# A change to a kernel

A Trainium2 kernel in raw Bass. Each change is traced through the code before it is run; then its result is given, and at the end why.

## The inputs

From the reference program:

~~~python
D_MODEL = 1024
BATCH = 1
SEQ = 256
DEPTH = 1
D_MIX = D_MODEL
CONV_WIDTH = D_MIX // 2
CONV_GROUPS = 8
CONV_K = 3
GLA_WIDTH = D_MIX - CONV_WIDTH
GLA_HEADS = 4
GLA_DV = GLA_WIDTH // GLA_HEADS
GLA_DK = GLA_DV // 2
GLA_RANK = 16
GLA_NORMALIZER = 16.0
GLA_CHUNK = 64
N_EXPERTS = 32
TOP_K = 4
D_FF = D_MODEL
SWIGLU_LIMIT = 7.0
SWIGLU_ALPHA = 1.702
MOE_BLOCK = 256
RMS_EPS = 1e-5
D_IN = 3 * CONV_WIDTH + 2 * GLA_HEADS * GLA_DK + 2 * GLA_WIDTH + GLA_RANK
kernel_name = "hybrid_conv_gla_moe_block"
_drawn_inputs = setup_inputs
def setup_inputs(seed: int = 0) -> dict:
    key = jax.random.key(seed)
    ks = jax.random.split(key, 17)
    f32 = jnp.float32
    def nrm(k, shape, scale):
        return jax.random.normal(k, shape, f32) * scale
    return {
        "x": nrm(ks[0], (BATCH, SEQ, D_MODEL), 1.0),
        "norm_mix_g": 1.0 + nrm(ks[1], (DEPTH, D_MODEL), 0.02),
        "w_in": nrm(ks[2], (DEPTH, D_MODEL, D_IN), D_MODEL ** -0.5),
        "conv_w": nrm(ks[3], (DEPTH, CONV_K, CONV_WIDTH), CONV_K ** -0.5),
        "w_gk_up": nrm(ks[4], (DEPTH, GLA_RANK, GLA_HEADS * GLA_DK), GLA_RANK ** -0.5),
        "b_gk_up": nrm(ks[5], (DEPTH, GLA_HEADS * GLA_DK), 0.1),
        "gla_norm_g": 1.0 + nrm(ks[6], (DEPTH, GLA_DV), 0.02),
        "w_out": nrm(ks[7], (DEPTH, D_MIX, D_MODEL), D_MIX ** -0.5),
        "norm_ffn_g": 1.0 + nrm(ks[8], (DEPTH, D_MODEL), 0.02),
        "w_router": nrm(ks[9], (DEPTH, D_MODEL, N_EXPERTS), D_MODEL ** -0.5),
        "b_router": nrm(ks[10], (DEPTH, N_EXPERTS), 0.01),
        "w_gate_up": nrm(ks[11], (DEPTH, N_EXPERTS, D_MODEL, 2 * D_FF), D_MODEL ** -0.5),
        "b_gate_up": nrm(ks[12], (DEPTH, N_EXPERTS, 2 * D_FF), 0.02),
        "w_down": nrm(ks[13], (DEPTH, N_EXPERTS, D_FF, D_MODEL), D_FF ** -0.5),
        "b_down": nrm(ks[14], (DEPTH, N_EXPERTS, D_MODEL), 0.02),
        "norm_final_g": 1.0 + nrm(ks[15], (D_MODEL,), 0.02),
    }
def setup_inputs(seed=0):
    import zlib
    import numpy as np
    out = dict(_drawn_inputs(seed))
    spreads = {}
    factors = {'gla_norm_g': 3.248,
     'b_router': 2.917,
     'b_gate_up': 6.225,
     'b_down': 7.204,
     'norm_final_g': 2.868}
    for name, (base, spread) in spreads.items():
        noise = np.random.default_rng([zlib.crc32(name.encode()), seed]).standard_normal(out[name].shape)
        drawn = base * np.exp(spread * noise) if base else spread * noise
        out[name] = jnp.asarray(drawn.astype(out[name].dtype))
    for name, factor in factors.items():
        out[name] = (out[name] * factor).astype(out[name].dtype)
    return out
~~~

## The kernel

This version passes the check below. Parts that the changes do not touch are left out, as marked.

~~~python
import numpy as np
import concourse.bass as bass
from concourse import mybir
from contextlib import ExitStack
P = 128
D = 1024
T = 256
TT = T // P
KT = D // P
CONV = 512
CT = CONV // P
TAPS = 3
# ... lines 13 to 15 left out
PAIRS = HEADS // 2
CH = 64
# ... lines 18 to 21 left out
E = 32
# ... lines 23 to 26 left out
EPS = 1e-5
# ... lines 28 to 31 left out
SPLITS = P // E
# ... lines 33 to 35 left out
FIRST_KS = ((0, 1), (1, 2), (2, 4), (4, KT))
GPAD = 64
CHUNK = 4096
SLOT_BYTES = 4 * CHUNK
RING = 12
BIG = 3.0e38
MIX_CHUNKS = 8
MIX_SLOTS = 6
# ... lines 44 to 49 stand in the diff
ORDER = (FREE, 2, 3, 4, 5, 6, 7, 8, 9, 0, 1, 10)
IN_PARTS = {10: 2, 12: 4, 13: 2, 14: 2, 15: 2, 16: 2, 17: 2}
QUARTER = 256
BY_K = CHUNK // KT
# ... lines 54 to 62 left out
def mix_slot(m):
    return m % MIX_SLOTS
# ... lines 65 to 68 left out
LOAD_ORDER = load_order()
# ... lines 70 to 79 left out
        self.first, self.odd = first, odd
# ... lines 81 to 92 left out
    for g, (it, j) in enumerate(LOAD_ORDER):
# ... lines 94 to 108 left out
def build(nc, x, x_cols, cols_in, w_qk, w_in, w_gk_down, w_gk_up, w_out, w_router, b_router, w_expert, b_gate_up, w_down_last, b_down, norm_final_g, out):
# ... lines 110 to 119 left out
    with ctx:
        def sem(name):
            return ctx.enter_context(nc.semaphore(name))
        def at(name, shape, offset, dt=f32):
            return nc.alloc_sbuf_tensor_at(name, shape, dt, offset=LOW + offset)
# ... lines 125 to 136 left out
        ring = [ring_pair[ORDER.index(i) // 2][:, ORDER.index(i) % 2 * CHUNK:(ORDER.index(i) % 2 + 1) * CHUNK] for i in range(RING)]
        xs = at("x_sb", [P, TT, D], 0)
        y_t = at("y_t", [P, KT, T], 8192)
# ... lines 140 to 143 left out
        gates4 = at("gates4", [P, TT, SPLITS, E], 8192 + 2048)
        act, gu_b = row((("act", [P, F // P, SLOTS], f32), ("gu_b", [P, 2, 4, SLOTS], f32)), 16384, 20480)
        (p_t, bdn, gates_t, bias_t, ident, ones, before, slot1, gates, rank1, chosen, table,
         cols, ss, ss3, rest, root, var, lnv, rstd, tmp2, eps_c, one_c, n_items, cnt, more, block_c, boff_c, exp_c, place, extra1,
         hot, n_f, lmax, four, ngt, ssh, minus_half) = row((
             ("p_t", [P, T], f32), ("bdn", [P, HALF], f32), ("gates_t", [P, TT, P], f32),
             ("bias_t", [P, 2, F // P, E], f32), ("ident", [P, P], f32),
# ... lines 151 to 157 stand in the diff
             ("hot", [E, BLOCKS - 1, EXTRA], f32), ("n_f", [1, BLOCKS - 1], f32),
             ("lmax", [P, TT, 8], f32), ("four", [P, TT, 8], f32), ("ngt", [P, TT], f32), ("ssh", [P, 2, TT], f32), ("minus_half", [P, 1], f32)), 20480, KEPT)
        before_at = 20480 + 4 * 1024 + 2048 + 2 * 512
        table_at = before_at + 2 * 512 + 3 * 256
        g8 = at("g8", [KT, P], before_at)
        table_f = at("table_f", [1, 2 * TABLE], table_at)
        br_bc = at("br_bc", [P, E], before_at + 2 * 512)
        h2 = at("h2", [P, TT, KT, P], 16384)
# ... lines 166 to 172 stand in the diff
            ("reset", [P, PAIRS * NCH, CH], f32), ("wgk", [P, KT, QUAD], f32), ("gkl", [P, T], f32)),
            slot_at(6), slot_end(6))
# ... lines 175 to 178 left out
        h_sums = at("h_sums", [P, 4, 4, P], slot_at(6))
# ... lines 180 to 189 left out
        junk = at("junk", [P, D], slot_at(9))
# ... lines 191 to 194 left out
        y_sums = at("y_sums", [P, 2, 4, P], slot_at(10) + 4 * (GPAD + KT * T))
# ... lines 196 to 209 left out
        bank = [ctx.enter_context(nc.psum_tensor(f"bank{i}", [P, 512], f32)) for i in range(4)]
# ... lines 211 to 222 left out
        s_slot = [sem(f"slot{i}_loaded") for i in range(RING)]
# ... lines 224 to 229 left out
        s_ss = sem("squares_summed")
        s_rest = sem("known_squares_ready")
# ... lines 232 to 238 left out
        s_tr = sem("transposed")
        s_trA = sem("transposed_kept_act")
        s_trD = sem("transposed_kept_dve")
# ... lines 242 to 247 left out
        s_prod = sem("block_product_ready")
# ... lines 249 to 271 left out
        s_sil = sem("silu_ready")
        s_ygla = sem("y_gla_ready")
# ... lines 274 to 281 stand in the diff
        s_lg = sem("logits_ready")
        s_lgk = sem("logits_less_max")
# ... lines 284 to 331 left out
        s_slot1x = sem("slot_table_ready")
        s_out = sem("out_stored")
# ... lines 334 to 340 stand in the diff
        def chunk_view(c, k):
            return ring[mix_slot(c)][:, :].rearrange("p (k n) -> p k n", k=k)
        def w_block(c, m, half):
# ... lines 344 to 358 stand in the diff
        block = ctx.enter_context(nc.Block())
        @block.sync
        def _(sp):
            for i, (k0, k1) in enumerate(FIRST_KS):
                c = slice(GPAD + k0 * T if i else 0, GPAD + k1 * T)
                src = x_cols[P * c.start:P * c.stop].rearrange("(p n) -> p n", p=P)
                sp.dma_start(g_h[:, c], src).then_inc(s_xc[i], 16)
            sp.dma_start(wgk[:, :, :], w_gk_down.rearrange("p (k r) -> p k r", k=KT)).then_inc(s_small, 16)
            sp.dma_start(wgu[:, :, :], w_gk_up.rearrange("r (a p) -> r a p", p=P)).then_inc(s_small, 16)
            for t in range(TT):
                sp.dma_start(xs[:, t, :], x_v[:, t, :]).then_inc(s_x[t], 16)
            for c in range(1, MIX_CHUNKS):
                if c == MIX_SLOTS:
                    sp.dma_start(ring[FREE][:, :], w_expert[0, 0][:, 0:CHUNK]).then_inc(s_slot[FREE], 16)
                if c >= MIX_SLOTS:
                    sp.wait_ge(s_pj, PROJ.index((c - MIX_SLOTS, 1)) + 1)
                src = w_in[c - 1] if c < WO else w_out[c - WO]
                if c == VV:
                    h = slice(0, CHUNK // 2)
                    sp.dma_start(ring[mix_slot(VV)][:, h], src[:, h]).then_inc(s_v0, 16)
                    h = slice(CHUNK // 2, CHUNK)
                    sp.dma_start(ring[mix_slot(VV)][:, h], src[:, h]).then_inc(s_slot[mix_slot(VV)], 16)
                    continue
                sp.dma_start(ring[mix_slot(c)][:, :], src).then_inc(s_slot[mix_slot(c)], 16)
            def load(it, j, e, c=slice(0, CHUNK)):
                at_c = slice(j % 2 * CHUNK + c.start, j % 2 * CHUNK + c.stop)
                if isinstance(e, int):
                    src = w_expert[e, j // 2][:, at_c]
                else:
                    src = w_expert[ds(e, 1), j // 2, :, at_c].rearrange("e p n -> p (e n)")
                sp.dma_start(ring[expert_slot(it, j)][:, c], src).then_inc(s_slot[expert_slot(it, j)], 16)
            def load_loop():
                with sp.Fori(LOOP_FROM, LOOP_TO, 2) as first:
                    for odd in range(2):
                        for i in range(ITEM_CHUNKS // 2):
                            sp.wait_ge(s_used, first * ITEM_CHUNKS + (odd * ITEM_CHUNKS + 2 * i + 1 - RING + 1))
                            sp.dma_start(ring_pair[odd * ITEM_CHUNKS // 2 + i][:, :],
# ... lines 396 to 406 stand in the diff
                if it in PAIRED:
                    if g == LOOP_FROM * ITEM_CHUNKS:
                        load_loop()
                    continue
                if g > 0:
                    if g < 5:
                        sp.wait_ge(s_prod, PRODUCTS * g)
                    elif g == 5:
                        sp.wait_ge(s_quad, QUADS * len(BLOCKED))
                    elif g == 6:
                        sp.wait_ge(s_o, 2)
                    elif g == 7:
                        sp.wait_ge(s_o, 2)
                    elif g == 8:
                        sp.wait_ge(s_ygla, 2)
                        sp.wait_ge(s_quad, QUADS * len(BLOCKED))
# ... lines 423 to 440 stand in the diff
                            else:
                                sp.wait_ge(s_half, g - RING)
                            load(it, j, it, slice(p * CHUNK // parts, (p + 1) * CHUNK // parts))
                    elif (it, j) in PIECES:
                        ends = PIECES[it, j]
                        for p in range(len(ends) - 1):
                            c = slice(ends[p], ends[p + 1])
                            at_c = slice(j % 2 * CHUNK + ends[p], j % 2 * CHUNK + ends[p + 1])
                            src = w_down_last[j - 4][:, c] if (it, j // 4) == (E - 1, 1) else w_expert[it, j // 2][:, at_c]
                            sp.dma_start(ring[expert_slot(it, j)][:, c], src).then_inc(s_piece[it, j][p], 16)
# ... lines 451 to 462 left out
            sp.dma_start(out_v[:, 0, HALF:D], y_out[:, 0, HALF:D]).then_inc(s_out, 16)
            sp.wait_ge(s_fin1, 1)
            sp.dma_start(out_v[:, 0, 0:HALF], y_out[:, 0, 0:HALF]).then_inc(s_out, 16)
            sp.wait_ge(s_fin, 2)
            sp.wait_ge(s_fin1, 2)
            sp.dma_start(out_v[:, 1, 0:HALF], y_out[:, 1, 0:HALF]).then_inc(s_out, 16)
            sp.wait_ge(s_fin, 3)
            sp.wait_ge(s_fin1, 3)
            sp.dma_start(out_v[:, 1, HALF:D], y_out[:, 1, HALF:D]).then_inc(s_out, 16)
# ... lines 472 to 475 left out
            def link(ins):
                steps[0] += 1
                ins.then_inc(s_pool, 1)
                pool.wait_ge(s_pool, steps[0])
# ... lines 480 to 520 left out
        def _(act_e):
            act_e.preload_act_table_set("natural_log_exp_and_others")
            for i, (k0, k1) in enumerate(FIRST_KS):
                c = slice(k0 * HALF, k1 * HALF)
                src = w_qk[P * c.start:P * c.stop].rearrange("(p n) -> p n", p=P)
# ... lines 526 to 528 left out
            def square_sum(t, junk):
                act_e.activation(junk, xs[:, t, :], ACT.Square, accum_out=ss[:, t:t + 1]).then_inc(s_ss, 1)
            roots = [0]
            def rsqrt(t, total, plus):
                roots[0] += 1
                c = slice(t, t + 1)
                act_e.activation(lnv[:, c], total, ACT.Ln, scale=1.0 / D, bias=plus).then_inc(s_lv, 1)
                act_e.wait_ge(s_lv, roots[0])
                act_e.activation(root[:, c], lnv[:, c], ACT.Exp, scale=-0.5).then_inc(s_rs, 1)
# ... lines 538 to 546 left out
            def keep_v(n):
                i = PROJ[n][1]
                act_e.wait_ge(s_pj, n + 1)
                act_e.activation(v_row[:, i, :], bank[n % 4][:, :], ACT.Copy, scale=rstd[:, i:i + 1]).then_inc(s_pk, 1)
# ... lines 551 to 562 left out
            def keep_part(c, p, product, src):
                act_e.wait_ge(s_prod, PRODUCTS * c + product)
                act_e.copy(parts_of[:, p, :, :], src).then_inc(s_part, 1)
# ... lines 566 to 577 left out
            for i in range(2):
                act_e.wait_ge(s_o, i + 1)
                act_e.activation(o_sq[:, 2 * i:2 * i + 2, :], bank[(7, 4)[i]][:, :].rearrange("p (a t) -> p a t", a=2),
                                 ACT.Square).then_inc(s_osq, 1)
            keep_parts(2)
            for i in range(2):
                act_e.wait_ge(s_ms, i + 1)
                o = o_r[:, 2 * i:2 * i + 2, :]
                act_e.activation(o, bank[5 + i][:, :].rearrange("p (a t) -> p a t", a=2), ACT.Ln,
                                 scale=1.0 / DV, bias=eps_c[:, 0:1]).then_inc(s_ol, 1)
# ... lines 588 to 590 left out
            def keep_x2(turned, t, k0, k1, src_bank):
                act_e.wait_ge(s_tr, turned)
# ... lines 593 to 619 stand in the diff
                act_e.wait_ge(s_xg, 1)
                act_e.copy(x_row[:, f * 256:(f + 1) * 256], bank[3][:, f * 256:(f + 1) * 256]).then_inc((s_xr_a, s_xr)[f], 1)
# ... lines 622 to 662 left out
            def squares(h, t, done, junk):
                c = slice(h * QUARTER, (h + 1) * QUARTER)
                act_e.activation(junk, y2[t][:, :, c], ACT.Square,
                                 accum_out=ssh[:, h, t:t + 1]).then_inc(done, 1)
# ... lines 667 to 709 left out
        def _(dve):
            steps = [0]
            def link(ins):
                steps[0] += 1
                ins.then_inc(s_dve, 1)
                dve.wait_ge(s_dve, steps[0])
            made = [0]
            def rstd_of(t, total, plus):
                c = slice(t, t + 1)
                dve.tensor_scalar(var[:, c], total, -0.5 / D, plus, ALU.mult, ALU.add).then_inc(s_rstd, 1)
                dve.wait_ge(s_rs, made[0] // 3 + 1)
                dve.wait_ge(s_rstd, made[0] + 1)
                dve.scalar_tensor_tensor(out=tmp2[:, c], in0=root[:, c], scalar=root[:, c], in1=var[:, c],
                                         op0=ALU.mult, op1=ALU.mult).then_inc(s_rstd, 1)
                dve.wait_ge(s_rstd, made[0] + 2)
                dve.scalar_tensor_tensor(out=rstd[:, c], in0=tmp2[:, c], scalar=1.5, in1=root[:, c],
                                         op0=ALU.add, op1=ALU.mult).then_inc(s_rstd, 1)
                dve.wait_ge(s_rstd, made[0] + 3)
                made[0] += 3
# ... lines 729 to 770 left out
            def quadrant(c, m, t, product, src, part):
                dst = quad_of((g_t, u_t, u_pad[:, :, TAPS - 1:], y_t)[c], m, t)
# ... lines 773 to 839 left out
            def keep_scores(b):
                dve.wait_ge(s_sc, b + 1)
                src = bank[5 + b][:, :].rearrange("p (a t c) -> p t a c", a=PAIRS, t=TT)
# ... lines 843 to 845 left out
            for n in range(NCH - 1):
                dve.wait_ge(s_kv, n + 1)
                kv = bank[(6, 7, 4)[n]][:, :].rearrange("p (a b v) -> p a b v", a=PAIRS, b=2)
                for b in range(2):
# ... lines 850 to 852 left out
                    else:
                        for a in range(PAIRS):
                            last = (n + 1) * CH - 1
# ... lines 856 to 868 left out
            dve.scalar_tensor_tensor(out=sil[:, :, :], in0=sil[:, :, :], scalar=cols[:, COL_GLA:COL_GLA + 1], in1=g_t[:, :, :],
                                     op0=ALU.mult, op1=ALU.mult).then_inc(s_sil, 1)
# ... lines 871 to 874 left out
            def convolve(i):
                for j in range(TAPS):
                    for c in range(2 * i, 2 * i + 2):
                        w = cols[:, COL_CONV + j * CT + c:COL_CONV + j * CT + c + 1]
                        src = u_pad[:, c, j:j + T]
                        if j == 0:
                            ins = dve.tensor_scalar(conv[:, c, :], src, w, None, ALU.mult)
                        else:
                            ins = dve.scalar_tensor_tensor(out=conv[:, c, :], in0=src, scalar=w, in1=conv[:, c, :],
                                                           op0=ALU.mult, op1=ALU.add)
                    link(ins)
            dve.wait_ge(s_late, 16 * 2)
            dve.tensor_tensor(wr_g[:, :, :], wr[:, :, :],
                              cols[:, COL_FFN:COL_FFN + KT].rearrange("p (k a) -> p k a", a=1).broadcast_to([P, KT, E]),
# ... lines 889 to 902 stand in the diff
            convolve(1)
            quad_12(2)
# ... lines 905 to 909 left out
            for i in range(2):
                r = slice(2 * i, 2 * i + 2)
                dve.wait_ge(s_or, i + 1)
                link(dve.tensor_tensor(o_r[:, r, :], bank[(7, 4)[i]][:, :].rearrange("p (a t) -> p a t", a=2),
                                       o_r[:, r, :], ALU.mult))
                dve.tensor_tensor(y_t[:, CT + i:KT:2, :], o_r[:, r, :], sil[:, i:HEADS:2, :],
                                  ALU.mult).then_inc(s_ygla, 1)
            dve.wait_ge(s_ygla, 2)
            dve.tensor_tensor(y_sums[:, 0, :, :], y_block(0, 1), y_block(0, 0), ALU.subtract).then_inc(s_ys, 1)
            quad_11(3)
# ... lines 920 to 969 stand in the diff
                dve.wait_ge(s_rk, t + 1)
                link(dve.scalar_tensor_tensor(out=rank1[:, t, :], in0=bank[5][:, t * E:(t + 1) * E], scalar=1.0,
                                              in1=chosen[:, t, :], op0=ALU.add, op1=ALU.mult))
# ... lines 973 to 997 stand in the diff
            dve.sem_inc(s_lgk, 1)
            dve.wait_ge(s_le, 1)
            link(dve.tensor_tensor(ex[:, :, :], ex[:, :, :], chosen[:, :, :], ALU.mult))
            link(dve.tensor_reduce(ngt[:, :], ex[:, :, :], AX.X, ALU.add))
            link(dve.reciprocal(ngt[:, :], ngt[:, :]))
            dve.tensor_tensor(gates[:, :, :], ex[:, :, :],
                              ngt[:, :].rearrange("p (t a) -> p t a", a=1).broadcast_to([P, TT, E]), ALU.mult).then_inc(s_gtk, 1)
# ... lines 1005 to 1014 left out
            def keep_turned(it):
                dve.wait_ge(s_xT, it + 1)
                g = cols[:, COL_FFN:COL_FFN + KT].rearrange("p (a f s) -> p a f s", a=2, s=1)
                dve.tensor_tensor(x_t_of(it)[:, :, :].rearrange("p (a f) s -> p a f s", a=2),
                                  bank[3][:, :].rearrange("p (f a s) -> p a f s", f=4, a=2),
                                  g.broadcast_to([P, 2, 4, SLOTS]), ALU.mult).then_inc(s_xt, 1)
            dve.tensor_copy(gates4[:, :, :, :], gates[:, :, :].rearrange("p t (a e) -> p t a e", a=1)
                            .broadcast_to([P, TT, SPLITS, E])).then_inc(s_gtk, 1)
            for i in range(2):
                dve.wait_ge((s_xT_a, s_xT)[i], 1)
                f = slice(2 * i, 2 * i + 2)
                dve.tensor_tensor(x_t[:, :, :].rearrange("p (a f) s -> p a f s", a=2)[:, :, f, :],
                                  bank[(2, 4)[i]][:, 0:256].rearrange("p (f a s) -> p a f s", f=2, a=2),
                                  cols[:, COL_FFN:COL_FFN + KT].rearrange("p (a f s) -> p a f s", a=2, s=1)[:, :, f, :]
                                  .broadcast_to([P, 2, 2, SLOTS]), ALU.mult).then_inc((s_xt_a, s_xt)[i], 1)
# ... lines 1030 to 1036 left out
            def place_extras():
                dve.wait_ge(s_pref, 1)
                link(dve.tensor_reduce(n_f[0:1, 0:1], bank[3][0:1, 64:64 + BLOCKS - 1], AX.X, ALU.add))
                dve.tensor_scalar(n_items[0:1, 0:1], n_f[0:1, 0:1], float(E), None, ALU.add).then_inc(s_items, 1)
# ... lines 1041 to 1144 left out
            for nn in range(2):
                c0 = nn * HALF + QUARTER
# ... lines 1147 to 1149 left out
        def _(pe):
            mm = nc.tensor.matmul
# ... lines 1152 to 1181 left out
            def project_blocked(c):
                quads, parts, sums = QUADS * c, PARTS * c, SUMS * c
# ... lines 1184 to 1268 left out
            for b in range(2):
# ... lines 1270 to 1272 left out
                for a in range(PAIRS):
                    for t in range(TT):
                        for c in range(2):
                            c0 = (a * TT + t) * P + c * CH
# ... lines 1277 to 1282 left out
            for b in range(2):
                for a in range(PAIRS):
                    for t in range(TT):
                        h = 2 * a + b
                        c0 = a * T + t * P
                        mm(bank[(7, 4)[b]][:, c0:c0 + P], v_row[:, t, h * DV:(h + 1) * DV], sc[:, t, h, :],
                           start=a == 0 and t == 0, stop=False, skip_group_check=True)
            for a in range(PAIRS):
                for n in range(1, NCH):
                    for b in range(2):
                        r = slice(DK * b, DK * (b + 1))
                        c0 = a * T + n * CH
# ... lines 1295 to 1299 left out
            for i in range(2):
                pe.wait_ge(s_osq, i + 1)
                mm(bank[5 + i][:, :], ones[:, :], o_sq[:, 2 * i:2 * i + 2, :].rearrange("p a t -> p (a t)"),
                   start=True, stop=True).then_inc(s_ms, 1)
            project_blocked(3)
            pe.wait_ge(s_ygla, 2)
# ... lines 1306 to 1355 stand in the diff
                    for c in range(SPLITS):
                        k = i * SPLITS + c
                        ins = mm(bank[4][c * E:(c + 1) * E, P:2 * P], wr_g[:, k, :], h2[:, 0, k, :],
                                 start=i == 0, stop=i == KT // SPLITS - 1)
                ins.then_inc(s_parts, 1)
            def sum_parts():
                pe.wait_ge(s_partk, 1)
                mm(bank[4][:, 0:E], parts_sb[:, :], ident4[:, :], start=True, stop=True).then_inc(s_lg, 1)
            def gather(ts=range(TT)):
                for t in ts:
                    for a in range(2):
                        ins = mm(bank[3][a * SLOTS:(a + 1) * SLOTS, :], p_row[:, t, :], xs[:, t, a * HALF:(a + 1) * HALF],
# ... lines 1368 to 1408 stand in the diff
            pe.wait_ge(s_cho, 2)
            mm(bank[5][:, E:2 * E], before[:, :], chosen[:, 1, :], start=False, stop=True).then_inc(s_rk, 1)
            for t in range(TT):
                ins = mm(bank[7][0:E, 256:257], chosen[:, t, :], ones[:, 0:1], start=t == 0, stop=t == TT - 1)
            ins.then_inc(s_cnt, 1)
            idle(1)
# ... lines 1415 to 1436 left out
            def count_extras():
# ... lines 1438 to 1440 left out
                mm(bank[3][0:1, 64:64 + nb], ones[0:E, 0:1], more[:, :], start=True, stop=True).then_inc(s_pref, 1)
# ... lines 1442 to 1515 left out
            def scatter(it):
                pe.wait_ge(s_z, number(it) + 1)
                first = isinstance(it, int) and it == 0
# ... lines 1519 to 1656 left out
def _lay_out(inputs):
# ... lines 1658 to 1665 left out
    first = [np.concatenate([g_mix, columns[:, 0:FIRST_KS[0][1] * T]], axis=1)]
# ... lines 1667 to 1678 left out
    last = np.asarray(inputs["w_down"])[0, E - 1].reshape(KT, P, 2, 2, QUARTER)
# ... lines 1680 to 1703 left out
~~~

## The check

Each version is built for the chip and then run in the instruction-level simulator with its race detector on. The run must end, and the outputs must be finite and agree with the reference within bounds. A version can fail by a data race, a semaphore race, a deadlock, NaN or inf, wrong values, a read of memory that it has not written, or a refusal by the build. The simulator fills memory that was never written with NaN and refuses most reads of bytes that still belong to an earlier tile.

## Change 1, to the kernel above

~~~diff
--- before.py
+++ after.py
@@ -44,6 +44,7 @@
 QK, VV, GG, UU, CC, BB, WO = range(7)
 BLOCKED = (GG, UU, CC, BB)
 PRODUCTS, SUMS, PARTS, QUADS = 7, 4, 4, 4
+FIRST, SECOND = PRODUCTS * len(BLOCKED), PRODUCTS * (len(BLOCKED) + 1)
 ITEM_CHUNKS = 6
 HALF = 512
 FREE = 11
@@ -151,7 +152,7 @@
              ("ones", [P, P], f32), ("before", [P, P], f32), ("slot1", [P, P], f32), ("gates", [P, TT, E], f32),
              ("rank1", [P, TT, E], f32), ("chosen", [P, TT, E], f32), ("table", [1, 2 * TABLE], i32),
              ("cols", [P, NCOLS], f32), ("ss", [P, TT], f32),
-             ("ss3", [P, 3], f32), ("rest", [P, 2], f32), ("root", [P, TT], f32), ("var", [P, TT], f32), ("lnv", [P, TT], f32), ("rstd", [P, TT], f32), ("tmp2", [P, TT], f32),
+             ("ss3", [P, 5], f32), ("rest", [P, 4], f32), ("root", [P, TT], f32), ("var", [P, TT], f32), ("lnv", [P, TT], f32), ("rstd", [P, TT], f32), ("tmp2", [P, TT], f32),
              ("eps_c", [P, 1], f32), ("one_c", [P, 1], f32), ("n_items", [1, 2], i32), ("cnt", [E, 1], f32),
              ("more", [E, BLOCKS - 1], f32), ("block_c", [E, BLOCKS - 1], f32), ("boff_c", [E, BLOCKS - 1], f32),
              ("exp_c", [E, 1], f32), ("place", [E, BLOCKS - 1], f32), ("extra1", [E, EXTRA], f32),
@@ -166,7 +167,7 @@
         wr_g, parts_sb, ident4 = row((
             ("wr_g", [P, KT, E], f32), ("parts_sb", [P, P], f32), ("ident4", [P, E], f32)), 24576, 26624)
         lg, left, ex = row((("lg", [P, TT, E], f32), ("left", [P, TT, E], f32), ("ex", [P, TT, E], f32)), 18432, 20480)
-        out_sum = at("out_sum", [P, 4, 2 * P], 16384)
+        out_sums = [at(f"out_sum{n}", [P, 4, 2 * P], 16384 + 4096 * n) for n in range(2)]
         gk, la, lb, e_neg, e_rem, k_rem, reset, wgk, gkl = row((
             ("gk", [P, PAIRS, T], f32), ("la", [P, PAIRS, T], f32), ("lb", [P, PAIRS, T], f32),
             ("e_neg", [P, PAIRS, T], f32), ("e_rem", [P, PAIRS, T], f32), ("k_rem", [P, PAIRS, T], f32),
@@ -274,8 +275,8 @@
         s_ys = sem("y_sum_ready")
         s_wsum = sem("out_weight_sum_ready")
         s_xo = sem("out_product_added")
-        s_op = sem("out_projected")
-        s_x2 = sem("x2_ready")
+        s_x2 = sem("second_out_product_added")
+        s_wsum2 = sem("second_out_weight_sum_ready")
         s_parts = sem("partial_logits_ready")
         s_partk = sem("partial_logits_kept")
         s_id4 = sem("stacked_identity_ready")
@@ -334,7 +335,6 @@
         s_dve = sem("dve_step")
         s_pool = sem("pool_step")
         PROJ = [(QK, 0), (QK, 1), ("gk", 0), (VV, 0), (VV, 1)]
-        OUT_BANK = (1, 2, 7)
         TURN_BANK = ((0, 3), (5, 6))
         def two_tiles(n):
             return bank[n % 4][:, :].rearrange("p (a t) -> p a t", a=2)
@@ -344,15 +344,15 @@
             return chunk_view(BLOCKED[c], KT)[:, 4 * half:4 * half + 4, 2 * P * m:2 * P * (m + 1)]
         def h_block(half, t):
             return h_t[:, 4 * half:4 * half + 4, t * P:(t + 1) * P]
-        def out_block(m, half):
+        def out_block(n, m, half):
             k = slice(0, CT) if half else slice(CT, KT)
-            return ring[mix_slot(WO)][:, :].rearrange("p (q k c) -> p q k c", q=2, k=KT)[:, m, k, :]
+            return ring[mix_slot(WO + n)][:, :].rearrange("p (q k c) -> p q k c", q=2, k=KT)[:, m, k, :]
         def y_block(half, t):
             k = slice(0, CT) if half else slice(CT, KT)
             return y_t[:, k, t * P:(t + 1) * P]
         def quad_of(x, m, t):
             return x[:, 2 * m:2 * m + 2, t * P:(t + 1) * P]
-        out_a, out_b, out_c, out_d = (bank[i][:, 0:2 * P] for i in (5, 6, 7, 4))
+        out_a, out_b, out_c, out_d = ([bank[i][:, 0:2 * P] for i in banks] for banks in ((5, 1), (6, 4), (7, 7), (4, 2)))
         acc_a, acc_b, acc_c, acc_d = (bank[i][:, 0:2 * P].rearrange("p (a t) -> p a t", a=2) for i in (1, 2, 3, 0))
         def weights(it, j):
             return ring[expert_slot(it, j)][:, :].rearrange("p (k a n) -> p k a n", k=4, a=2)
@@ -396,11 +396,13 @@
                                          w_expert[ds(first + odd, 1), i].rearrange("e p n -> p (e n)")).then_inc(
                                              s_slot[signal_slot(InLoop(first, odd), 2 * i)], 16)
             def load_biases():
+                sp.wait_ge(s_prod, SECOND + PRODUCTS)
+                load(1, 4, 1, slice(0, CHUNK // 4))
                 sp.wait_ge(s_lg, 2)
                 sp.dma_start(bdn[:, :], b_down).then_inc(s_bdn, 16)
                 sp.wait_ge(s_p0, 2)
                 sp.dma_start(bias_t[:, :, :, :], b_gate_up.rearrange("p (a f e) -> p a f e", a=2, f=F // P)).then_inc(s_bias, 16)
-            for g in [0, 1, 2, 6, 7, 3, 4, 5, 8, 11, 9, 10] + list(range(12, len(LOAD_ORDER))):
+            for g in [0, 1, 2, 6, 7, 3, 4, 5, 8, 9, 10, 11] + list(range(12, len(LOAD_ORDER))):
                 it, j = LOAD_ORDER[g]
                 if g == RING:
                     load_biases()
@@ -423,18 +425,19 @@
                     elif g == 9:
                         sp.wait_ge(s_prod, PRODUCTS * (len(BLOCKED) + 1))
                     elif g == 10:
-                        sp.wait_ge(s_op, 2)
+                        sp.wait_ge(s_prod, SECOND + 5)
+                        sp.wait_ge(s_wsum2, 4)
                     elif g == 11:
-                        sp.wait_ge(s_prod, PRODUCTS * len(BLOCKED) + 6)
+                        sp.wait_ge(s_prod, SECOND + 6)
                     elif g not in IN_PARTS:
                         sp.wait_ge(s_used, g - RING + 1)
                     if g in IN_PARTS:
                         parts = IN_PARTS[g]
                         for p in range(parts):
                             if g == 10:
-                                if p == 1:
-                                    sp.wait_ge(s_op, 3)
-                            elif p == parts - 1:
+                                load(it, j, it, slice(CHUNK // 4, CHUNK))
+                                break
+                            if p == parts - 1:
                                 sp.wait_ge(s_used, g - RING + 1)
                             elif g == RING:
                                 sp.wait_ge(s_quarter, p + 1)
@@ -593,27 +596,33 @@
                 c0 = k0 % 4 * P
                 act_e.copy(h2[:, t, k0:k1, :],
                            src_bank[:, c0:c0 + (k1 - k0) * P].rearrange("p (a t) -> p a t", t=P)).then_inc(s_trA, 1)
-            def square_part(i, c0, c1, junk):
-                act_e.activation(junk, xs[:, 1, c0:c1], ACT.Square, accum_out=ss3[:, i:i + 1]).then_inc(s_ss, 1)
+            squares_done = [TT]
+            def square_part(i, t, c0, c1):
+                act_e.wait_ge(s_ss, squares_done[0])
+                act_e.activation(bank[0][:, 0:c1 - c0], xs[:, t, c0:c1], ACT.Square, accum_out=ss3[:, i:i + 1]).then_inc(s_ss, 1)
+                squares_done[0] += 1
             keep_x2(1, 0, 0, 4, bank[0])
+            act_e.wait_ge(s_trA, 1)
             act_e.wait_ge(s_xo, 9)
-            square_part(0, 0, 512, h2[:, 0, 4:8, :])
-            act_e.wait_ge(s_x2, 1)
-            square_sum(0, h2[:, 1, :, :].rearrange("p k t -> p (k t)"))
-            act_e.wait_ge(s_ss, TT + 2)
-            rsqrt(0, ss[:, 0:1], eps_c[:, 0:1])
+            square_part(0, 0, 0, 512)
+            square_part(1, 1, 0, 512)
+            act_e.wait_ge(s_x2, 7)
+            square_part(2, 0, 512, 1024)
+            act_e.wait_ge(s_rest, 1)
+            act_e.wait_ge(s_ss, TT + 3)
+            rsqrt(0, ss3[:, 2:3], rest[:, 0:1])
             keep_x2(3, 0, 4, 8, bank[3])
-            keep_x2(2, 1, 0, 4, bank[5])
+            keep_x2(4, 1, 0, 4, bank[5])
+            act_e.wait_ge(s_x2, 8)
+            square_part(3, 1, 768, 1024)
             act_e.wait_ge(s_parts, 1)
             act_e.copy(parts_sb[:, :], bank[4][:, P:2 * P]).then_inc(s_partk, 1)
-            act_e.wait_ge(s_x2, 2)
-            square_part(1, 512, 768, h2[:, 0, 0:2, :])
-            keep_x2(4, 1, 4, 6, bank[6])
-            act_e.wait_ge(s_x2, 3)
-            square_part(2, 768, 1024, h2[:, 0, 2:4, :])
-            act_e.wait_ge(s_rest, 1)
-            act_e.wait_ge(s_ss, TT + 4)
-            rsqrt(1, ss3[:, 2:3], rest[:, 0:1])
+            keep_x2(5, 1, 6, 8, bank[6])
+            act_e.wait_ge(s_x2, 9)
+            square_part(4, 1, 512, 768)
+            act_e.wait_ge(s_rest, 2)
+            act_e.wait_ge(s_ss, TT + 5)
+            rsqrt(1, ss3[:, 4:5], rest[:, 2:3])
             act_e.wait_ge(s_lgk, 1)
             act_e.activation(ex[:, :, :], ex[:, :, :], ACT.Exp).then_inc(s_le, 1)
             for f in range(2):
@@ -889,14 +898,20 @@
                               ALU.mult).then_inc(s_wr, 1)
             dve.tensor_reduce(ident4[:, :], ident[:, :].rearrange("p (c e) -> p e c", c=SPLITS), AX.X, ALU.add).then_inc(s_id4, 1)
             dve.wait_ge(s_slot[mix_slot(WO)], 16)
-            dve.tensor_tensor(out_sum[:, :, :], out_block(1, 0), out_block(1, 1), ALU.add).then_inc(s_wsum, 1)
-            dve.tensor_tensor(out_block(1, 0), out_block(0, 0), out_block(1, 0), ALU.subtract).then_inc(s_wsum, 1)
+            for n, done in enumerate((s_wsum, s_wsum2)):
+                if n == 1:
+                    dve.wait_ge(s_slot[mix_slot(WO + 1)], 16 * 2)
+                dve.tensor_tensor(out_sums[n][:, :, :], out_block(n, 1, 0), out_block(n, 1, 1), ALU.add).then_inc(done, 1)
+                if n == 0:
+                    dve.tensor_tensor(out_block(0, 1, 0), out_block(0, 0, 0), out_block(0, 1, 0), ALU.subtract).then_inc(s_wsum, 1)
             sum_2(2)
             sum_4(2)
             dve.wait_ge(s_quad, 2 * QUADS)
             quad_11(2)
             sum_1(3)
             sum_3(3)
+            dve.wait_ge(s_wsum2, 1)
+            dve.tensor_tensor(out_block(1, 1, 0), out_block(1, 0, 0), out_block(1, 1, 0), ALU.subtract).then_inc(s_wsum2, 1)
             quad_22(2)
             quad_21(2)
             dve.wait_ge(s_quad, 2 * QUADS + 3)
@@ -920,50 +935,67 @@
             quad_22(3)
             quad_21(3)
             quad_12(3)
-            LAST_BLOCK = PRODUCTS * len(BLOCKED)
             dve.wait_ge(s_quad, QUADS * len(BLOCKED))
             dve.tensor_tensor(h_block(0, 1), y_block(1, 1), y_block(0, 1), ALU.subtract).then_inc(s_ys, 1)
             dve.wait_ge(s_ys, 1)
             dve.tensor_tensor(y_sums[:, 1, :, :], y_block(1, 1), y_sums[:, 0, :, :], ALU.subtract).then_inc(s_ys, 1)
             dve.wait_ge(s_ys, 3)
-            dve.wait_ge(s_prod, LAST_BLOCK)
+            dve.wait_ge(s_prod, FIRST)
             dve.tensor_tensor(h_block(1, 1), y_block(1, 0), y_sums[:, 1, :, :], ALU.subtract).then_inc(s_ys, 1)
-            def add_product(m, t, src):
-                c = slice(2 * P * m, 2 * P * (m + 1))
-                dve.tensor_tensor(xs[:, t, c], xs[:, t, c], src, ALU.add).then_inc(s_xo, 1)
-            dve.wait_ge(s_prod, LAST_BLOCK + 1)
-            add_product(0, 0, out_a)
+            def add_product(n, m, t, src):
+                c = slice(HALF * n + 2 * P * m, HALF * n + 2 * P * (m + 1))
+                dve.tensor_tensor(xs[:, t, c], xs[:, t, c], src[n], ALU.add).then_inc((s_xo, s_x2)[n], 1)
+            dve.wait_ge(s_prod, FIRST + 1)
+            add_product(0, 0, 0, out_a)
             dve.wait_ge(s_wsum, 1)
-            dve.tensor_tensor(out_block(0, 0), out_sum[:, :, :], out_block(0, 0), ALU.subtract).then_inc(s_wsum, 1)
-            dve.wait_ge(s_prod, LAST_BLOCK + 2)
-            add_product(1, 1, out_c)
-            dve.wait_ge(s_prod, LAST_BLOCK + 3)
+            dve.tensor_tensor(out_block(0, 0, 0), out_sums[0][:, :, :], out_block(0, 0, 0), ALU.subtract).then_inc(s_wsum, 1)
+            dve.wait_ge(s_prod, FIRST + 2)
+            add_product(0, 1, 1, out_c)
+            dve.wait_ge(s_prod, FIRST + 3)
             dve.wait_ge(s_wsum, 3)
-            dve.tensor_tensor(out_block(0, 1), out_block(0, 1), out_block(0, 0), ALU.subtract).then_inc(s_wsum, 1)
+            dve.tensor_tensor(out_block(0, 0, 1), out_block(0, 0, 1), out_block(0, 0, 0), ALU.subtract).then_inc(s_wsum, 1)
             dve.wait_ge(s_xo, 1)
-            add_product(0, 0, out_b)
-            dve.wait_ge(s_prod, LAST_BLOCK + 4)
+            add_product(0, 0, 0, out_b)
+            dve.wait_ge(s_prod, FIRST + 4)
             dve.wait_ge(s_xo, 2)
-            add_product(1, 1, out_d)
-            dve.wait_ge(s_prod, LAST_BLOCK + 5)
-            add_product(0, 1, out_a)
-            add_product(1, 0, out_a)
+            add_product(0, 1, 1, out_d)
+            dve.wait_ge(s_prod, FIRST + 5)
+            add_product(0, 0, 1, out_a)
+            add_product(0, 1, 0, out_a)
             dve.wait_ge(s_xo, 4)
-            add_product(1, 1, out_a)
-            dve.wait_ge(s_prod, LAST_BLOCK + 6)
+            add_product(0, 1, 1, out_a)
+            dve.wait_ge(s_prod, FIRST + 6)
             dve.wait_ge(s_xo, 6)
-            add_product(1, 0, out_d)
-            dve.wait_ge(s_prod, LAST_BLOCK + 7)
+            add_product(0, 1, 0, out_d)
+            dve.wait_ge(s_prod, FIRST + 7)
             dve.wait_ge(s_xo, 5)
-            add_product(0, 1, out_c)
-            def add_out(n, t, c0, c1, src):
-                dve.wait_ge(s_op, n + 1)
-                dve.tensor_tensor(xs[:, t, c0:c1], xs[:, t, c0:c1], src, ALU.add).then_inc(s_x2, 1)
-            def choose(t):
-                link(dve.scalar_tensor_tensor(out=lg[:, t, :], in0=bank[4][:, t * E:(t + 1) * E], scalar=rstd[:, t:t + 1],
+            add_product(0, 0, 1, out_c)
+            dve.wait_ge(s_prod, SECOND + 1)
+            dve.tensor_tensor(out_block(1, 0, 0), out_sums[1][:, :, :], out_block(1, 0, 0), ALU.subtract).then_inc(s_wsum2, 1)
+            add_product(1, 0, 0, out_a)
+            dve.wait_ge(s_prod, SECOND + 2)
+            add_product(1, 1, 1, out_d)
+            dve.wait_ge(s_prod, SECOND + 3)
+            add_product(1, 0, 1, out_a)
+            add_product(1, 1, 0, out_a)
+            dve.wait_ge(s_x2, 2)
+            add_product(1, 1, 1, out_a)
+            dve.wait_ge(s_prod, SECOND + 4)
+            add_product(1, 0, 0, out_b)
+            dve.wait_ge(s_wsum2, 3)
+            dve.tensor_tensor(out_block(1, 0, 1), out_block(1, 0, 1), out_block(1, 0, 0), ALU.subtract).then_inc(s_wsum2, 1)
+            dve.wait_ge(s_ss, TT + 1)
+            link(dve.tensor_scalar(rest[:, 0:1], ss3[:, 0:1], 1.0 / D, EPS, ALU.mult, ALU.add))
+            dve.tensor_scalar(rest[:, 1:2], rest[:, 0:1], -0.5, None, ALU.mult).then_inc(s_rest, 1)
+            dve.wait_ge(s_prod, SECOND + 5)
+            dve.wait_ge(s_x2, 4)
+            add_product(1, 1, 0, out_d)
+            def raw_to_logits(t):
+                link(dve.scalar_tensor_tensor(out=lg[:, t, :], in0=bank[(4, 2)[t]][:, 0:E], scalar=rstd[:, t:t + 1],
                                               in1=br_bc[:, :], op0=ALU.mult, op1=ALU.add))
                 link(dve.max(out=lmax[:, t, :], in_=lg[:, t, :]))
                 link(dve.tensor_copy(four[:, t, 0:TOP], lmax[:, t, 0:TOP]))
+            def choose(t):
                 link(dve.match_replace(out=left[:, t, :], in_to_replace=four[:, t, :], in_values=lg[:, t, :], imm_value=-BIG))
                 dve.tensor_tensor(chosen[:, t, :], left[:, t, :], lg[:, t, :], ALU.not_equal).then_inc(s_cho, 1)
             def rank_and_place(t):
@@ -973,25 +1005,31 @@
                 dve.tensor_scalar(p_row[:, t, :], slot1[:, 0:SLOTS], rank1[:, t, 0:1], rstd[:, t:t + 1],
                                   ALU.is_equal, ALU.mult).then_inc(s_p0, 1)
             dve.memset(four[:, :, TOP:8], BIG)
-            add_out(0, 0, 512, 1024, bank[OUT_BANK[0]][:, :])
-            dve.wait_ge(s_ss, TT + 2)
-            rstd_of(0, ss[:, 0:1], -0.5 * EPS)
-            add_out(1, 1, 512, 768, bank[OUT_BANK[1]][:, 0:256])
+            dve.wait_ge(s_rest, 1)
+            dve.wait_ge(s_ss, TT + 3)
+            rstd_of(0, ss3[:, 2:3], rest[:, 1:2])
+            dve.wait_ge(s_prod, SECOND + 6)
+            dve.wait_ge(s_x2, 5)
+            add_product(1, 1, 1, out_c)
+            dve.wait_ge(s_ss, TT + 4)
+            link(dve.tensor_tensor(rest[:, 3:4], ss3[:, 1:2], ss3[:, 3:4], ALU.add))
+            link(dve.tensor_scalar(rest[:, 2:3], rest[:, 3:4], 1.0 / D, EPS, ALU.mult, ALU.add))
+            dve.tensor_scalar(rest[:, 3:4], rest[:, 2:3], -0.5, None, ALU.mult).then_inc(s_rest, 1)
             dve.wait_ge(s_lg, 1)
+            raw_to_logits(0)
+            dve.wait_ge(s_prod, SECOND + 7)
+            dve.wait_ge(s_x2, 3)
+            add_product(1, 0, 1, out_c)
             choose(0)
+            dve.wait_ge(s_tr, 6)
+            dve.tensor_copy(h2[:, 1, 4:6, :], bank[6][:, 0:2 * P].rearrange("p (a t) -> p a t", a=2)).then_inc(s_trD, 1)
             dve.wait_ge(s_const, 3)
             rank_and_place(0)
-            dve.wait_ge(s_ss, TT + 3)
-            link(dve.tensor_tensor(rest[:, 1:2], ss3[:, 0:1], ss3[:, 1:2], ALU.add))
-            link(dve.tensor_scalar(rest[:, 0:1], rest[:, 1:2], 1.0 / D, EPS, ALU.mult, ALU.add))
-            dve.tensor_scalar(rest[:, 1:2], rest[:, 0:1], -0.5, None, ALU.mult).then_inc(s_rest, 1)
-            dve.wait_ge(s_rest, 1)
-            add_out(2, 1, 768, 1024, bank[OUT_BANK[2]][:, 0:256])
-            dve.wait_ge(s_tr, 5)
-            dve.tensor_copy(h2[:, 1, 6:8, :], bank[6][:, 2 * P:4 * P].rearrange("p (a t) -> p a t", a=2)).then_inc(s_trD, 1)
-            dve.wait_ge(s_ss, TT + 4)
-            rstd_of(1, ss3[:, 2:3], rest[:, 1:2])
+            dve.wait_ge(s_rest, 2)
+            dve.wait_ge(s_ss, TT + 5)
+            rstd_of(1, ss3[:, 4:5], rest[:, 3:4])
             dve.wait_ge(s_lg, 2)
+            raw_to_logits(1)
             choose(1)
             rank_and_place(1)
             link(dve.tensor_tensor(ex[:, :, :], lg[:, :, :], lmax[:, :, 0:1].broadcast_to([P, TT, E]), ALU.subtract))
@@ -1306,50 +1344,42 @@
             def idle(n):
                 for _ in range(n):
                     mm(bank[1][:, 0:P], ones[:, :], before[:, :], start=True, stop=True)
-            def multiply_rows(acc, y, w, first, last):
-                for k in range(CT):
+            def multiply_rows(acc, y, w, first, last, ks=range(CT)):
+                for k in ks:
                     ins = mm(acc, y[:, k, :], w[:, k, :], start=first and k == 0, stop=last and k == CT - 1, skip_group_check=True)
-                ins.then_inc(s_prod, 1)
+                if CT - 1 in ks:
+                    ins.then_inc(s_prod, 1)
             def out_project_blocked():
-                multiply_rows(out_a, y_block(0, 0), out_block(0, 0), True, False)
+                multiply_rows(out_a[0], y_block(0, 0), out_block(0, 0, 0), True, False)
                 pe.wait_ge(s_wsum, 1)
                 pe.wait_ge(s_ys, 1)
-                multiply_rows(out_c, y_sums[:, 0, :, :], out_sum, True, False)
+                multiply_rows(out_c[0], y_sums[:, 0, :, :], out_sums[0], True, False)
                 pe.wait_ge(s_quad, QUADS * 3 + 3)
-                multiply_rows(out_b, y_block(1, 0), out_block(0, 1), True, True)
+                multiply_rows(out_b[0], y_block(1, 0), out_block(0, 0, 1), True, True)
                 pe.wait_ge(s_wsum, 2)
                 pe.wait_ge(s_ys, 2)
-                multiply_rows(out_d, h_block(0, 1), out_block(1, 0), True, False)
+                multiply_rows(out_d[0], h_block(0, 1), out_block(0, 1, 0), True, False)
                 pe.wait_ge(s_ys, 3)
                 pe.wait_ge(s_wsum, 3)
                 pe.wait_ge(s_xo, 1)
-                multiply_rows(out_a, y_sums[:, 1, :, :], out_block(0, 0), False, True)
+                multiply_rows(out_a[0], y_sums[:, 1, :, :], out_block(0, 0, 0), False, True)
                 pe.wait_ge(s_ys, 4)
                 pe.wait_ge(s_xo, 4)
-                multiply_rows(out_d, h_block(1, 1), out_block(1, 1), False, True)
+                multiply_rows(out_d[0], h_block(1, 1), out_block(0, 1, 1), False, True)
                 pe.wait_ge(s_quad, QUADS * 4)
                 pe.wait_ge(s_wsum, 4)
-                multiply_rows(out_c, y_block(1, 1), out_block(0, 1), False, True)
-            def out_project(t, q, js):
-                w = ring[mix_slot(WO + 1)][:, :].rearrange("p (q k c) -> p q k c", q=2, k=KT)[:, q, :, :]
-                if (t, q) == (0, 0) and 0 in js:
-                    pe.wait_ge(s_slot[mix_slot(WO + 1)], 16 * 2)
-                dst = bank[OUT_BANK[t + q if t else 0]]
-                c0 = 0 if t else 256 * q
-                for k in js:
-                    ins = mm(dst[:, c0:c0 + 256], y_t[:, k, t * P:(t + 1) * P], w[:, k, :], start=k == 0, stop=k == KT - 1)
-                if KT - 1 in js and (t, q) != (0, 0):
-                    ins.then_inc(s_op, 1)
+                multiply_rows(out_c[0], y_block(1, 1), out_block(0, 0, 1), False, True)
             def transpose_x(t, k0, k1):
                 for k in range(k0, k1):
                     ins = nc.tensor.transpose(bank[TURN_BANK[t][k // 4]][:, k % 4 * P:(k % 4 + 1) * P],
                                               xs[:, t, k * P:(k + 1) * P], ident[:, :])
                 ins.then_inc(s_tr, 1)
-            def logits(t, k0, k1):
-                for k in range(k0, k1):
-                    ins = mm(bank[4][:, t * E:(t + 1) * E], h2[:, t, k, :], wr_g[:, k, :],
-                             start=k == 0, stop=k == KT - 1)
-                if k1 == KT:
+            def logits(ks, first=False, last=False):
+                dst = bank[2][:, 0:P].rearrange("p (a e) -> p a e", a=SPLITS)
+                for k in ks:
+                    ins = mm(dst, h2[:, 1, k, :], wr_g[:, k, :].rearrange("p (a e) -> p a e", a=1).broadcast_to([P, SPLITS, E]),
+                             start=first and k == ks[0], stop=last and k == ks[-1])
+                if last:
                     ins.then_inc(s_lg, 1)
             def logits_in_parts():
                 for i in range(KT // SPLITS):
@@ -1368,41 +1398,49 @@
                                  start=t == 0, stop=t == TT - 1)
                 if TT - 1 in ts:
                     ins.then_inc(s_xg, 1)
-            every = range(KT)
             out_project_blocked()
-            out_project(0, 0, range(4))
+            pe.wait_ge(s_slot[mix_slot(WO + 1)], 16 * 2)
+            multiply_rows(out_a[1], y_block(0, 0), out_block(1, 0, 0), True, False)
+            pe.wait_ge(s_wsum2, 2)
+            multiply_rows(out_d[1], h_block(0, 1), out_block(1, 1, 0), True, False)
             pe.wait_ge(s_xo, 8)
             transpose_x(0, 0, 4)
-            out_project(0, 0, range(4, KT))
+            pe.wait_ge(s_wsum2, 3)
+            pe.wait_ge(s_x2, 1)
+            multiply_rows(out_a[1], y_sums[:, 1, :, :], out_block(1, 0, 0), False, True)
+            multiply_rows(out_b[1], y_block(1, 0), out_block(1, 0, 1), True, True)
+            pe.wait_ge(s_x2, 2)
+            multiply_rows(out_d[1], h_block(1, 1), out_block(1, 1, 1), False, True)
+            pe.wait_ge(s_x2, 6)
+            transpose_x(0, 4, 6)
             pe.wait_ge(s_xo, 9)
+            multiply_rows(out_c[1], y_sums[:, 0, :, :], out_sums[1], True, False, range(2))
+            pe.wait_ge(s_x2, 7)
+            transpose_x(0, 6, 8)
+            multiply_rows(out_c[1], y_sums[:, 0, :, :], out_sums[1], True, False, range(2, CT))
             transpose_x(1, 0, 4)
-            out_project(0, 1, every)
-            out_project(1, 0, range(4))
-            pe.wait_ge(s_x2, 1)
-            transpose_x(0, 4, 8)
-            out_project(1, 0, range(4, KT))
             pe.wait_ge(s_wr, 1)
             pe.wait_ge(s_trA, 2)
             logits_in_parts()
+            pe.wait_ge(s_wsum2, 4)
+            pe.wait_ge(s_x2, 8)
+            multiply_rows(out_c[1], y_block(1, 1), out_block(1, 0, 1), False, True, range(2))
+            transpose_x(1, 6, 8)
             pe.wait_ge(s_id4, 1)
-            out_project(1, 1, range(3))
             sum_parts()
-            pe.wait_ge(s_x2, 2)
+            multiply_rows(out_c[1], y_block(1, 1), out_block(1, 0, 1), False, True, range(2, CT))
+            pe.wait_ge(s_trA, 3)
+            logits(range(0, 2), first=True)
+            pe.wait_ge(s_x2, 9)
+            pe.wait_ge(s_trA, 4)
             transpose_x(1, 4, 6)
-            out_project(1, 1, range(3, 6))
+            logits(range(2, 4))
+            logits(range(6, 8))
             pe.wait_ge(s_const, 3)
             pe.wait_ge(s_cho, 1)
-            pe.wait_ge(s_trA, 3)
             mm(bank[5][:, 0:E], before[:, :], chosen[:, 0, :], start=True, stop=True).then_inc(s_rk, 1)
-            logits(1, 0, 4)
-            out_project(1, 1, range(6, KT))
-            pe.wait_ge(s_trA, 4)
-            logits(1, 4, 6)
-            pe.wait_ge(s_x2, 3)
-            transpose_x(1, 6, 8)
-            idle(2)
             pe.wait_ge(s_trD, 1)
-            logits(1, 6, 8)
+            logits(range(4, 6), last=True)
             pe.wait_ge(s_p0, 1)
             mm(bank[5][:, E:2 * E], ones[:, :], chosen[:, 0, :], start=True, stop=False)
             gather([0])
~~~

### Trace

1. Hunks in order.
 - FIRST = 28, SECOND = 35.
 - `ss3` becomes 5 wide and `rest` 4.
 - `out_sum` becomes `out_sums[0]`, `out_sums[1]` at 16384 and 20480.
 - `s_op` goes, `s_wsum2` comes, `s_x2` is renamed.
 - `OUT_BANK` goes; `out_block` takes n; out_a to out_d become bank pairs (5,1), (6,4), (7,7), (4,2).
 - sync: loads g = 9, 10, 11 are reordered, 10 and 11 with new waits; g = 10 is split, its first quarter moving into `load_biases`.
 - ACT: squares go through bank 0, with new `keep_x2` order.
 - DVE: early sums for chunk WO+1, a second set of `add_product`, new `rest` arithmetic, split `choose`.
 - PE: a second seven-product pass, reordered transposes, `logits` in bank 2.

2. Numbering of the second pass. `multiply_rows` increments only if `CT - 1 in ks`, CT = 4. PE order: out_a 36, out_d 37, out_a 38, out_b 39, out_d 40, out_c (`range(2)` silent, `range(2, CT)`) 41, out_c 42. That is SECOND+1 to +7, and each DVE wait names the matching product.

3. Is the algebra still the same with out_d before out_c? First pass: tile (m=1,t=1) gets first out_c, first out_d and accumulated out_a. Second pass: (1,1) gets out_d at +2, out_a at +3, out_c at +6. (0,0) gets out_a at +1 and out_b at +4; (1,0) gets out_a at +3 and out_d at +5; (0,1) gets out_a at +3 and out_c at +7. The same set. Operands match too: h01·w10, h11·w11, y_sums1·w00', y_sums0·sum, y11·w01'.

4. Weights of chunk 7. `s_wsum2`: 1 = sum, 2 = block(1,0), 3 = block(0,0), 4 = block(0,1).
 - Write 3 follows SECOND+1, the raw block's last PE reader; PE waits 3 before product +3.
 - Write 4 follows SECOND+4, when raw block(0,1) has been used, and `dve.wait_ge(s_wsum2, 3)`; PE waits 4 before the last out_c.
 - The early DVE wait for `s_slot[1]` at 32: the VV half gave 16 and chunk 7 gives the rest. Its load needs `s_pj` at 5, the VV projection, which precedes the score work DVE has already consumed. No cycle.

5. Does out_sums[1], at 20480 to 24576, collide with anything? `h2` at 16384 is 2·8·128·4 = 8192 bytes, so h2[:,1] is exactly that range; p_t, bdn, gates_t (1024+2048+1024) lie there too. First h2[:,1] write: `keep_x2(4, 1, 0, 4, bank[5])` waits s_tr 4. Transposes count (0,0:4)=1, (0,4:6)=2, (0,6:8)=3, and (1,0:4)=4, which is issued after `multiply_rows(out_c[1], ..., range(2, CT))`. The Trainium skill's TensorE page says matmuls start and complete in program order, so out_sums[1] has been read. DVE's own read of it precedes s_wsum2 3, which PE awaited. `bdn` waits s_lg 2, later still. wr_g begins at 24576, just clear. Any earlier tenants of that range would be in lines left out.

6. PSUM reuse.
 - Banks 1 and 2: block 3's quadrants are complete through `pe.wait_ge(s_quad, QUADS * 4)`. Accumulation into bank 1 waits s_x2 1, into bank 2 waits s_x2 2.
 - Bank 4: out_d[0] is last read at s_xo 8, awaited before out_b[1]; out_b[1] is read at s_x2 6, awaited before `logits_in_parts`.
 - Bank 7: out_c[0] is read at s_xo 9, awaited; the second accumulation waits s_x2 8, the count after the +6 read.
 - Bank 5: transposes (1,0:4) follow s_xo 9; the rank product follows s_trA 3.
 - Bank 6: columns 256:512 are turned at s_tr 5 and kept by ACT as s_trA 4; PE waits 4 before writing columns 0:256, and DVE reads those at s_tr 6.
 - Bank 3: ACT waits s_tr 3, after both halves.
 - Bank 2 for `logits`: out_d[1] is read at s_x2 7, awaited. No same-bank pair remains unordered.

7. ACT writes squares into bank 0. The output is fp32 of at most 512 columns, one whole bank, and legal. `act_e.wait_ge(s_trA, 1)` covers its earlier read; each part waits `s_ss` at the previous count, from TT = 2. Parts reach 3, 4, 5, 6, 7. DVE waits TT+1, TT+3, TT+4, TT+5 for ss3[0], [2], [3], [4], as numbered.

8. RMS arithmetic. t=0: rest0 = ss3[0]/D + EPS, rest1 = −0.5·rest0, and ss3[2] covers columns 512:1024. t=1: rest3 = ss3[1]+ss3[3], rest2 = that/D + EPS, rest3 becomes −0.5·rest2, and ss3[4] covers 512:768. Complete. Chained writes use `link`; the final one is awaited through s_rest. Two more `rsqrt` calls as before, so lv, rs and rstd counts hold.

9. DVE read-after-write on xs. (0,1) out_c waits s_x2 3, (1,0) out_d waits 4, (1,1) out_c waits 5, (1,1) out_a waits 2; (0,0) out_b follows the wait for 2, past its writer 1. Readers: transpose (0,4:6) at 6, (0,6:8) at 7, (1,6:8) at 8 (columns 768:1024), (1,4:6) at 9 (columns 512:768). All match step 3.

10. Loads over live weights. Chunk 7 has layout (q=2, k=8, c=256). g=10 refills elements 1024 to 4095 after SECOND+5 and s_wsum2 4. Still live then is only block(0,1): q=0, k 0:4, elements 0 to 1023. That quarter goes out after SECOND+7. Two increments of 16 remain, matching IN_PARTS 2. The literal (1,4) equals g = 10 with six chunks per item, if `load_order`, left out, is plain at the start. g=11 is slot 10, where y_sums lies at elements 2112 to 3135; its last reader is +6, the load's wait. g=9 is slot 0, finished at 35.

11. `logits`: dst [P,4,32] in bank 2, rhs a zero-step broadcast of wr_g, N = 128. The moving operand keeps its partitions in dim 0. Order 0,1,2,3,6,7,4,5: start at 0, stop at 5. Sources: trA 3, trA 4, trD 1. DVE reads columns 0:32, one whole copy. lg (18432) aliases h2[:,0,4:8], but is first written after s_lg 1, past `logits_in_parts`.

12. Is there a cycle? DVE at s_ss TT+1 needs ACT part 0, which needs xo 9, already given. PE at s_x2 7 needs that same step. ACT rsqrt(0) needs rest 1, given before. DVE at s_lg 1 needs s_partk; ACT reaches it after x2 8, which DVE gave earlier. DVE at SECOND+7 needs only PE after `sum_parts`. DVE at s_tr 6 needs x2 9 and trA 4, both supplied. PE at trD 1 comes after s_cho 1, given before the copy. No cycle.

13. Space: `ss3` and `rest` together hold 16 bytes more; KEPT is not printed, so the total cannot be formed. Fixed offsets (`before_at`, `table_at`) lie before ss3 and do not move. Semaphore total is unchanged.

14. No printed line yields a fault. The riskiest new access is out_sums[1] under h2[:,1], closed by s_tr 4 coming after the last read; next is the three-quarter refill of slot 1, closed by SECOND+5 with s_wsum2 4. Residual doubt is in possible unseen early tenants of 20480 to 24576 and in KEPT. The forecast is a pass.

Verdict before the run: it passes the check (chance of passing: 81 in 100).

### Result

The version passed the check. It also gave the right result on a Trainium2 chip.

## Why change 1 passed

A near version failed with a data race:

~~~text
PsumBankConflict: PSUM bank conflict (core 0): DVE READ(y0) and the earlier PE WRITE(y0) both use PSUM bank 4, partitions 0-31, and nothing orders them: the earlier instruction is PE instruction #427 and engine DVE is only synchronized with PE instructions through #423.
Prior Instruction I-2288 :  PE Matmult out=[dt.float32@y0_set+256:[[1024, 128], [1, 128]]] in=[dt.float32@wr_g_108_set+32:[[256, 128], [0, 4], [1, 32]], dt.float32@h2_107_set+1152:[[2048, 128], [1, 128]]] start_tensor_calc=False stop_tensor_calc=False tile_size=(128, 128) tile_position=(0, 0) 
[cut]
~~~

From that version to this one:

~~~diff
--- before.py
+++ after.py
@@ -398,5 +398,5 @@
             def load_biases():
                 sp.wait_ge(s_prod, SECOND + PRODUCTS)
-                load(*LOAD_ORDER[10], 0 + LOAD_ORDER[10][0], slice(0, CHUNK // 4))
+                load(1, 4, 1, slice(0, CHUNK // 4))
                 sp.wait_ge(s_lg, 2)
                 sp.dma_start(bdn[:, :], b_down).then_inc(s_bdn, 16)
@@ -992,5 +992,5 @@
             add_product(1, 1, 0, out_d)
             def raw_to_logits(t):
-                link(dve.scalar_tensor_tensor(out=lg[:, t, :], in0=bank[4][:, 2 * P * t:2 * P * t + E], scalar=rstd[:, t:t + 1],
+                link(dve.scalar_tensor_tensor(out=lg[:, t, :], in0=bank[(4, 2)[t]][:, 0:E], scalar=rstd[:, t:t + 1],
                                               in1=br_bc[:, :], op0=ALU.mult, op1=ALU.add))
                 link(dve.max(out=lmax[:, t, :], in_=lg[:, t, :]))
@@ -1376,5 +1376,5 @@
                 ins.then_inc(s_tr, 1)
             def logits(ks, first=False, last=False):
-                dst = bank[4][:, 2 * P:3 * P].rearrange("p (a e) -> p a e", a=SPLITS)
+                dst = bank[2][:, 0:P].rearrange("p (a e) -> p a e", a=SPLITS)
                 for k in ks:
                     ins = mm(dst, h2[:, 1, k, :], wr_g[:, k, :].rearrange("p (a e) -> p a e", a=1).broadcast_to([P, SPLITS, E]),
~~~

The easiest place to break is where the second tile's logits are accumulated while VectorE is still reading the first tile's. `sum_parts` puts tile 0's raw logits in `bank[4][:, 0:E]`. PE then goes on to `logits(range(0, 2), first=True)` without waiting for VectorE to have read them. Two lines keep that right: `dst = bank[2][:, 0:P]...` and the read `bank[(4, 2)[t]][:, 0:E]`. Bank 2 was free, since its last `out_d[1]` read gives `s_x2` 7, which PE awaits; tile 1's read waits for `s_lg` 2.

The near version had `dst = bank[4][:, 2 * P:3 * P]`. The prior instruction I-2288 writes at element +256, with `wr_g` at +32 (k = 1) and `h2` at +1152 (tile 1, k = 1), so it is the second matmul of that first `logits` call. The reader is likely `raw_to_logits(0)`. The message has DVE synchronized through #423; if that is `sum_parts`, two matmuls of the last `out_c` product and two logits matmuls follow, ending at #427.

The rule is in the message and in the Trainium skill's PSUM page: engines collide by bank and quadrant, even at disjoint columns.

The trace in hindsight. The forecast was right. Steps 6 and 11 decide it: bank 2 is free once `s_x2` 7 is awaited, and `logits` uses it. Step 6 is thin at the deciding spot: it never sets VectorE's read of `bank[4][:, 0:E]` beside the tile 1 logits matmuls, and step 14 ranks `out_sums[1]` as riskiest.

Step 5's possible earlier tenants, step 10's layout of `load_order` and step 13's `KEPT` rested on left-out lines. The pass settles these doubts for the simulator, and the right result on a chip agrees.

To carry over. When an accumulation for one tile is issued while another engine may still read the previous tile's result, check that the two lie in different PSUM banks or quadrants or that a wait orders them; separate columns of one bank and quadrant are not enough.
